# A change to a kernel

A Trainium2 kernel in Tile for eight cores. Each change is traced through the code before it is run; then its result is given, and at the end why.

## The reference

~~~python
import jax, jax.numpy as jnp
from jax import lax
import numpy as np
D_MODEL = 2048
BATCH = 1
SEQ = 256
DEPTH = 2
N_A_LAYERS = DEPTH // 2
N_B_LAYERS = DEPTH - N_A_LAYERS
POOL_WINDOWS = (2, 4, 8, 16)
N_POOL_GROUPS = len(POOL_WINDOWS)
POOL_GROUP_DIM = D_MODEL // N_POOL_GROUPS
HEAD_DIM = 128
N_HEADS = D_MODEL // HEAD_DIM
Q_BLOCK = 128
N_GROUPS = 4
EXPERTS_PER_GROUP = 4
N_EXPERTS = N_GROUPS * EXPERTS_PER_GROUP
TOP_K_IN_GROUP = 2
D_FF_EXPERT = D_MODEL // 4
EPS = 1e-6
kernel_name = "hybrid_pool_stickbreak_hmoe"
def rmsnorm(x, g):
    xf = x.astype(jnp.float32)
    y = xf * lax.rsqrt(jnp.mean(xf * xf, axis=-1, keepdims=True) + EPS)
    return (y * g.astype(jnp.float32)).astype(x.dtype)
def pool_mixer(x, pool_w, pool_scale):
    B, S, D = x.shape
    xf = x.reshape(B, S, N_POOL_GROUPS, POOL_GROUP_DIM).astype(jnp.float32)
    csum = jnp.cumsum(xf, axis=1)
    pos = jnp.arange(S)
    outs = []
    for gi, w in enumerate(POOL_WINDOWS):
        c = csum[:, :, gi]
        c_prev = jnp.pad(c, ((0, 0), (w, 0), (0, 0)))[:, :S]
        cnt = jnp.minimum(pos + 1, w).astype(jnp.float32)[None, :, None]
        outs.append((c - c_prev) / cnt - xf[:, :, gi])
    pooled = jnp.stack(outs, axis=2).astype(x.dtype)
    y = jnp.einsum("bsgc,gcd->bsgd", pooled, pool_w).reshape(B, S, D)
    return y * pool_scale
def head_rms(x, g):
    xf = x.astype(jnp.float32)
    y = xf * lax.rsqrt(jnp.mean(xf * xf, axis=-1, keepdims=True) + EPS)
    return (y * g.astype(jnp.float32)).astype(x.dtype)
def shared_kv(h, kv_norm, w_kv, k_norm):
    B, S, D = h.shape
    kv = rmsnorm(h, kv_norm) @ w_kv
    k, v = jnp.split(kv, 2, axis=-1)
    k = head_rms(k.reshape(B, S, N_HEADS, HEAD_DIM), k_norm)
    v = v.reshape(B, S, N_HEADS, HEAD_DIM)
    return k.transpose(0, 2, 1, 3), v.transpose(0, 2, 1, 3)
def stick_breaking(q, k, v):
    S = q.shape[2]
    scale = HEAD_DIM ** -0.5
    outs = []
    for b0 in range(0, S, Q_BLOCK):
        n_k = b0 + Q_BLOCK
        qb = q[:, :, b0:n_k]
        kb = k[:, :, :n_k]
        vb = v[:, :, :n_k]
        z = jnp.einsum("bhqd,bhkd->bhqk", qb, kb).astype(jnp.float32) * scale
        t_pos = b0 + jnp.arange(Q_BLOCK)
        s_pos = jnp.arange(n_k)
        causal = s_pos[None, :] < t_pos[:, None]
        log_keep = jnp.where(causal, jax.nn.log_sigmoid(-z), 0.0)
        after = lax.cumsum(log_keep, axis=3, reverse=True) - log_keep
        a = jnp.where(causal, jnp.exp(jax.nn.log_sigmoid(z) + after), 0.0)
        outs.append(jnp.einsum("bhqk,bhkd->bhqd", a.astype(vb.dtype), vb))
    return jnp.concatenate(outs, axis=2)
def stick_breaking_layer(x, k, v, w_q, q_norm, w_o):
    B, S, D = x.shape
    q = head_rms((x @ w_q).reshape(B, S, N_HEADS, HEAD_DIM), q_norm)
    o = stick_breaking(q.transpose(0, 2, 1, 3), k, v)
    return o.transpose(0, 2, 1, 3).reshape(B, S, D) @ w_o
def hier_moe(x, w_grp, b_grp, w_rt, b_rt, w_gate, w_up, w_down):
    B, S, D = x.shape
    T = B * S
    xt = x.reshape(T, D)
    grp_logits = (xt @ w_grp + b_grp).astype(jnp.float32)
    grp_prob = jax.nn.softmax(grp_logits, axis=-1)
    g_idx = jnp.argmax(grp_logits, axis=-1)
    g_w = jnp.take_along_axis(grp_prob, g_idx[:, None], axis=-1)
    exp_logits = (jnp.einsum("td,gde->tge", xt, w_rt) + b_rt).astype(jnp.float32)
    sel = jnp.take_along_axis(exp_logits, g_idx[:, None, None], axis=1)[:, 0]
    top_v, top_i = lax.top_k(sel, TOP_K_IN_GROUP)
    top_w = jax.nn.softmax(top_v, axis=-1) * g_w
    within = jnp.sum(jax.nn.one_hot(top_i, EXPERTS_PER_GROUP, dtype=jnp.float32)
                     * top_w[..., None], axis=1)
    gate = (jax.nn.one_hot(g_idx, N_GROUPS, dtype=jnp.float32)[:, :, None]
            * within[:, None, :]).reshape(T, N_EXPERTS).astype(x.dtype)
    h = jax.nn.silu(jnp.einsum("td,edf->tef", xt, w_gate)) * jnp.einsum("td,edf->tef", xt, w_up)
    y = jnp.einsum("tef,efd->td", h * gate[:, :, None], w_down)
    return y.reshape(B, S, D)
def setup_float32(seed: int = 0) -> dict:
    key = jax.random.key(0)
    ks = jax.random.split(key, 20)
    f32 = jnp.float32
    D, C, HD, F = D_MODEL, POOL_GROUP_DIM, HEAD_DIM, D_FF_EXPERT
    def nrm(k, shape, fan_in):
        return jax.random.normal(k, shape, f32) * fan_in ** -0.5
    def gain(k, shape):
        return 1.0 + 0.05 * jax.random.normal(k, shape, f32)
    return {
        "x": jax.random.normal(ks[0], (BATCH, SEQ, D), f32),
        "norm_mix": gain(ks[1], (DEPTH, D)),
        "norm_ffn": gain(ks[2], (DEPTH, D)),
        "pool_w": nrm(ks[3], (N_A_LAYERS, N_POOL_GROUPS, C, C), C),
        "pool_scale": gain(ks[4], (N_A_LAYERS, D)),
        "kv_norm": gain(ks[5], (D,)),
        "w_kv": nrm(ks[6], (D, 2 * D), D),
        "k_norm": gain(ks[7], (HD,)),
        "w_q": nrm(ks[8], (N_B_LAYERS, D, D), D),
        "q_norm": gain(ks[9], (N_B_LAYERS, HD)),
        "w_o": nrm(ks[10], (N_B_LAYERS, D, D), D),
        "moe_w_grp": nrm(ks[11], (DEPTH, D, N_GROUPS), D),
        "moe_b_grp": 0.01 * jax.random.normal(ks[12], (DEPTH, N_GROUPS), f32),
        "moe_w_rt": nrm(ks[13], (DEPTH, N_GROUPS, D, EXPERTS_PER_GROUP), D),
        "moe_b_rt": 0.01 * jax.random.normal(ks[14], (DEPTH, N_GROUPS, EXPERTS_PER_GROUP), f32),
        "moe_w_gate": nrm(ks[15], (DEPTH, N_EXPERTS, D, F), D),
        "moe_w_up": nrm(ks[16], (DEPTH, N_EXPERTS, D, F), D),
        "moe_w_down": nrm(ks[17], (DEPTH, N_EXPERTS, F, D), F),
    }
def reference_float32(x, norm_mix, norm_ffn, pool_w, pool_scale, kv_norm, w_kv, k_norm,
              w_q, q_norm, w_o, moe_w_grp, moe_b_grp, moe_w_rt, moe_b_rt,
              moe_w_gate, moe_w_up, moe_w_down):
    h = x
    k = v = None
    for i in range(DEPTH):
        if i < N_A_LAYERS:
            h = h + pool_mixer(rmsnorm(h, norm_mix[i]), pool_w[i], pool_scale[i])
        else:
            j = i - N_A_LAYERS
            if j == 0:
                k, v = shared_kv(h, kv_norm, w_kv, k_norm)
            h = h + stick_breaking_layer(rmsnorm(h, norm_mix[i]), k, v,
                                         w_q[j], q_norm[j], w_o[j])
        h = h + hier_moe(rmsnorm(h, norm_ffn[i]), moe_w_grp[i], moe_b_grp[i],
                         moe_w_rt[i], moe_b_rt[i], moe_w_gate[i], moe_w_up[i],
                         moe_w_down[i])
    return h
_drawn_inputs = setup_float32
def setup_float32(seed=0):
    import zlib
    import numpy as np
    out = dict(_drawn_inputs(seed))
    spreads = {}
    factors = {'k_norm': 3.891, 'q_norm': 3.918, 'moe_b_grp': 5.177, 'moe_b_rt': 4.401}
    for name, (base, spread) in spreads.items():
        noise = np.random.default_rng([zlib.crc32(name.encode()), seed]).standard_normal(out[name].shape)
        drawn = base * np.exp(spread * noise) if base else spread * noise
        out[name] = __import__('jax').numpy.asarray(drawn.astype(out[name].dtype))
    for name, factor in factors.items():
        out[name] = (out[name] * factor).astype(out[name].dtype)
    return out
def setup_inputs():
    return {k: jnp.asarray(v).astype(jnp.bfloat16) for k, v in setup_float32(0).items()}
def reference(**inputs):
    out = reference_float32(**{k: v.astype(jnp.float32) for k, v in inputs.items()})
    return jax.tree.map(lambda v: v.astype(jnp.bfloat16), out)
~~~

## The kernel

This version passes the check below. Parts that the changes do not touch are left out, as marked.

~~~python
import numpy as np
import concourse.bass as bass
from concourse import mybir
from concourse.libnrt import ArmIdentity
from concourse.replica_groups import get_dma_mask_from_physical
F32 = mybir.dt.float32
F16 = mybir.dt.float16
B16 = mybir.dt.bfloat16
ALU = mybir.AluOpType
ACT = mybir.ActivationFunctionType
AX = mybir.AxisListType
EPS = 1e-6
D = 2048
CAP = 64
GROUPS = [list(range(8))]
ALL = ("core_a", "core_b", "hbm")
SYNC = mybir.DependencyInfo(mybir.DependencyClass.Sync, mybir.DependencyReason.DATA)
NOSYNC = mybir.DependencyInfo(mybir.DependencyClass.NoSync, mybir.DependencyReason.DATA)
LNEXP = "natural_log_exp_and_others"
SILU = "silu_and_others"
def input_shard_spec():
    return {
        "pool_w": (None, ("core_a", "core_b"), None, "hbm"),
        "pool_scale": (None, ALL),
        "w_q": (None, None, ALL),
        "w_o": (None, None, ALL),
        "moe_w_grp": (None, ALL, None),
        "moe_w_rt": (None, None, ALL, None),
        "moe_w_gate": (None, ALL, None, None),
        "moe_w_up": (None, ALL, None, None),
        "moe_w_down": (None, ALL, None, None),
    }
# ... lines 33 to 50 left out
def kernel(tc, ins, outs):
# ... lines 52 to 59 left out
    ET = mybir.EngineType
# ... lines 61 to 66 left out
    ):
        def psum(dt=F32, n=512):
            return pp.tile([128, n], dt, name="bank", tag="bank")
        mm = nc.tensor.matmul
        turn = [0]
        def collective(**kw):
            turn[0] += 1
            return tc.collective(replica_groups=GROUPS, stream="s%d" % (turn[0] % 4), **kw)
        def warm(n):
            ps = psum()
            for _ in range(n):
                mm(ps[:, 0:512], lhsT=ones16[:], rhs=cf16[:, 0:512], start=True, stop=True)
        queue = []
        def wload(shape, src, gate=None):
            t = ring.tile(shape, B16, name="wt", tag="w")
            d = nc.sync.dma_start(out=t[:], in_=src)
            if len(queue) >= 3:
                tc.add_manual_dep(d.ins, queue[-3].ins.name, SYNC, reason="depth")
            if gate is not None:
                tc.add_manual_dep(d.ins, gate.ins.name, SYNC, reason="gate")
            queue.append(d)
            return t
        def moe_item(it):
            l, c, e, k = it
            if k == "d":
                return [128, 2048], ins["moe_w_down"][l, e, c * 128 : (c + 1) * 128, :]
            nm = "moe_w_gate" if k == "g" else "moe_w_up"
            return [128, 4, 512], ins[nm][l, e, c * 512 : (c + 1) * 512, :].rearrange("(k p) f -> p k f", p=128)
        def attn_item(it):
            base, hlf = it
            rows = slice(hlf * 1024, (hlf + 1) * 1024)
            src = {
                "q": lambda: ins["w_q"][0, rows, :],
                "k": lambda: ins["w_kv"][rows, bass.ds(pid * 256, 256)],
                "v": lambda: ins["w_kv"][rows, bass.ds(pid * 256 + 2048, 256)],
                "o": lambda: ins["w_o"][0, rows, :],
            }[base]()
            return [128, 8, 256], src.rearrange("(k p) c -> p k c", p=128)
        W = {}
        def load(items, gate=None):
            for i, it in enumerate(items):
                shape, src = moe_item(it) if len(it) == 4 else attn_item(it)
                W[it] = wload(shape, src, gate if i == 0 else None)
        def moe_items(l):
            gu = [(l, c, e, k) for c in range(4) for e in range(2) for k in ("g", "u")]
            return gu + [(l, kf, e, "d") for kf in range(4) for e in range(2)]
        attn_items = [(b, h) for b in ("k", "q", "v", "o") for h in range(2)]
        wq = moe_items(0) + attn_items + moe_items(1)
        wpos = [0]
        def feed(n, gate=None):
            load(wq[wpos[0] : wpos[0] + n], gate)
            wpos[0] += n
        sched = tc.manual_schedule(engines={ET.PE, ET.Activation, ET.DVE, ET.SP})
        sched.__enter__()
        xg = cp.tile([128, 2, 512], B16, name="xg")
# ... lines 122 to 124 left out
        cf16 = cp.tile([128, 512 + CAP], F16, name="cf16")
        nc.scalar.dma_start(out=cf16[:], in_=cf_d[:, :])
        band = cp.tile([128, 384], F16, name="band")
        nc.scalar.dma_start(out=band[:], in_=band_d[bass.ds(grp, 1), :, :].rearrange("o p f -> (o p) f"))
        pw = cp.tile([128, 4, 256], B16, name="pw")
        nc.sync.dma_start(out=pw[:], in_=ins["pool_w"][0, 0].rearrange("(k p) d -> p k d", p=128))
        rrow = wk.tile([10, 1024], B16, name="rrow", tag="pf")
        nc.scalar.dma_start(out=rrow[0:8, :], in_=ins["moe_w_rt"].rearrange("l g d n -> (l g) (d n)"))
        nc.scalar.dma_start(out=rrow[8:10, :], in_=ins["moe_w_grp"].rearrange("l d n -> l (d n)"))
        vr = cp.tile([72, 128], B16, name="vr")
# ... lines 135 to 140 left out
        nc.sync.dma_start(out=vr[71:72, :], in_=ins["q_norm"][:, :])
        tab0 = nc.scalar.preload_act_table_set(LNEXP)
        feed(1)
        id16 = cf16[:, 0:128]
        tri16 = cf16[:, 256:384]
        mask16 = cf16[:, 384:512]
        iota16 = cf16[:, 512:]
        onesf = cp.tile([128, 128], F32, name="onesf")
        nc.vector.memset(onesf[:], 1.0)
        negones = cp.tile([128, 128], F32, name="negones")
        nc.vector.memset(negones[:], -1.0)
        ones16 = cp.tile([128, 128], F16, name="ones16")
        nc.vector.memset(ones16[:], 1.0)
        onesb = cp.tile([128, 128], B16, name="onesb")
        nc.vector.memset(onesb[:], 1.0)
        epst = cp.tile([128, 1], F32, name="epst")
        nc.vector.memset(epst[:], EPS)
        omax = cp.tile([128, 2], F32, name="omax")
        ovf = cp.tile([1, 1], mybir.dt.int32, name="ovf")
        xo = cp.tile([128, 2, 256], B16, name="xo")
        nc.vector.tensor_copy(xo[:], xg[:, :, bass.ds(par * 256, 256)])
        ssp = wk.tile([128, 2], F32, name="ssp")
        for tt in range(2):
            jk = wk.tile([128, 256], B16, name="jk", bufs=2)
            gate = nc.scalar.activation(jk[:], xo[:, tt, :], ACT.Square, accum_out=ssp[:, tt : tt + 1])
        ssa = wk.tile([128, 8, 2], F32, name="ssa")
        with collective(shared_outs=[ssa[:]], sems=1) as cc:
            (r,) = cc.sems
            inc = cc.remote_dma_broadcast_einops(ssa[:], ssp[:], remote_sem=r, repeat="R p f -> S p R f")
            cc.wait_inc(r, inc, acquire=[ssa[:]])
        feed(4, gate)
        brow = cp.tile([1, 2, 20], B16, name="brow")
        nc.gpsimd.dma_start(out=brow[:, :, 0:4], in_=ins["moe_b_grp"].rearrange("(o l) n -> o l n", o=1))
        nc.gpsimd.dma_start(out=brow[:, :, 4:20], in_=ins["moe_b_rt"].rearrange("(o l) g e -> o l (g e)", o=1))
        grow = cp.tile([1, 2, 256], B16, name="grow")
        nc.gpsimd.dma_start(out=grow[:], in_=ins["norm_ffn"][:, bass.ds(pid * 256, 256)].rearrange("(o l) d -> o l d", o=1))
        idb = cp.tile([128, 128], B16, name="idb")
        nc.vector.tensor_copy(idb[:], id16)
        cf = cp.tile([128, 256], F32, name="cf")
        nc.vector.tensor_copy(cf[:], cf16[:, 0:256])
        identf = cf[:, 0:128]
        negtri = cf[:, 128:256]
        xtp = psum().rearrange("p (j t) -> p j t", j=2)
        for j in range(2):
            for tt in range(2):
                mm(xtp[:, j, tt * 128 : (tt + 1) * 128], lhsT=xo[:, tt, j * 128 : (j + 1) * 128], rhs=idb[:], start=True, stop=True)
        xT = wk.tile([128, 2, 256], F32, name="xT", tag="xT")
        nc.vector.tensor_copy(xT[:], xtp)
        vps = psum(B16, 128)
        nc.tensor.transpose(vps[:, 0:72], vr[:], idb[0:72, 0:72])
        vc = cp.tile([128, 72], F32, name="vc")
        nc.vector.tensor_copy(vc[:], vps[:, 0:72])
        gqk = cp.tile([128, 1], F32, name="gqk")
        nc.vector.scalar_tensor_tensor(out=gqk[:], in0=vc[:, 70:71], scalar=128.0 ** -0.5, in1=vc[:, 71:72], op0=ALU.mult, op1=ALU.mult)
        gob = cp.tile([128, 2, 2], F32, name="gob")
        wr = cp.tile([128, 2, 2, 20], F32, name="wr")
        rps = psum(B16, 1024)[:, 0:80].rearrange("p (j n r) -> p j n r", j=2, n=4)
        for j in range(2):
            for n in range(4):
# ... lines 200 to 206 left out
        ssx = wk.tile([128, 2], F32, name="ssx")
        nc.vector.tensor_reduce(out=ssx[:], in_=ssa[:].rearrange("p r c -> p c r"), axis=AX.X, op=ALU.add)
        lnx = cp.tile([128, 2], F32, name="lnx")
        nc.scalar.activation(lnx[:], ssx[:], ACT.Ln, bias=epst[:], scale=1.0 / D)
        rx = cp.tile([128, 2], F32, name="rx")
        nc.scalar.activation(rx[:], lnx[:], ACT.Exp, scale=-0.5)
        xn = wk.tile([128, 2, 512], F16, name="xn", tag="xn")
        nc.vector.tensor_scalar(out=xn[:, 0, :], in0=xg[:, 0, :], scalar1=rx[:, 0:1], scalar2=None, op0=ALU.mult)
        nc.scalar.activation(xn[:, 1, :], xg[:, 1, :], ACT.Copy, scale=rx[:, 1:2])
        pf = wk.tile([128, 4, 256], F16, name="pf", tag="pf")
# ... lines 217 to 219 left out
        for c in range(4):
            mm(plp[c][:, 128:256], lhsT=xn[:, 1, c * 128 : (c + 1) * 128], rhs=band[:, 256:384], start=False, stop=True)
            if c % 2 == 0:
                nc.vector.tensor_scalar(out=pf[:, c, :], in0=plp[c][:, 0:256], scalar1=vc[:, c : c + 1], scalar2=None, op0=ALU.mult)
            else:
                nc.scalar.activation(pf[:, c, :], plp[c][:, 0:256], ACT.Copy, scale=vc[:, c : c + 1])
        yp = [psum() for _ in range(2)]
        h0 = cp.tile([128, 2, 256], F32, name="h0")
        for j in range(2):
            for c in range(4):
                mm(yp[j][:, 0:256], lhsT=pw[:, c, j * 128 : (j + 1) * 128], rhs=pf[:, c, :], start=(c == 0), stop=(c == 3))
            nc.vector.scalar_tensor_tensor(out=h0[:, j, :], in0=yp[j][:, 0:256], scalar=vc[:, 4 + j : 5 + j], in1=xT[:, j, :], op0=ALU.mult, op1=ALU.add)
        bbf = cp.tile([128, 2, 20], F32, name="bbf")
        gob_row = cp.tile([128, 2, 256], B16, name="gob_row")
        bps = psum()
        mm(bps[:, 0:40], lhsT=onesb[0:1, :], rhs=brow[:].rearrange("o l n -> o (l n)"), start=True, stop=True)
        gps = psum()
        mm(gps[:, 0:512], lhsT=onesb[0:1, :], rhs=grow[:].rearrange("o l d -> o (l d)"), start=True, stop=True)
        nc.vector.tensor_copy(bbf[:], bps[:, 0:40].rearrange("p (l n) -> p l n", l=2))
        nc.scalar.copy(gob_row[:], gps[:, 0:512].rearrange("p (l d) -> p l d", l=2))
        def diag_bcast(col2, dst):
            dg = wk.tile([128, 256], F32, name="dg")
            for tt in range(2):
                nc.vector.tensor_scalar(out=dg[:, tt * 128 : (tt + 1) * 128], in0=identf, scalar1=col2[:, tt : tt + 1], scalar2=None, op0=ALU.mult)
            ps = psum()
            mm(ps[:, 0:256], lhsT=onesf[:], rhs=dg[:], start=True, stop=True)
            return lambda: nc.vector.tensor_copy(dst, ps[:, 0:256])
        def bc(ap2, n):
            return ap2.unsqueeze(2).to_broadcast([128, 2, n])
        def moe_send(l, hT, s_col, st, hook=None):
            lp = psum()
            tp = psum()
            def logits(j):
                for tt in range(2):
                    mm(lp[:, tt * 20 : tt * 20 + 20], lhsT=hT[:, j, tt * 128 : (tt + 1) * 128], rhs=wr[:, l, j, :], start=(j == 0 and tt == 0), stop=(j == 1), skip_group_check=True)
            def flip(j):
                for tt in range(2):
                    nc.tensor.transpose(tp[:, tt * 256 + j * 128 : tt * 256 + (j + 1) * 128], hT[:, j, tt * 128 : (tt + 1) * 128], identf)
            logits(0)
            flip(0)
            flip(1)
            logits(1)
            plg = wk.tile([128, 2, 21], F32, name="plg")
            for tt in range(2):
                jk = wk.tile([128, 256], B16, name="jk", bufs=2)
                nc.scalar.activation(jk[:], tp[:, tt * 256 : (tt + 1) * 256], ACT.Square, accum_out=plg[:, tt, 20:21])
            g1 = nc.vector.tensor_copy(plg[:, :, 0:20], lp[:, 0:40].rearrange("p (a b) -> p a b", a=2))
            pu_ = wk.tile([128, 512], F16, name="pu_")
            for tt in range(2):
                g2 = nc.vector.scalar_tensor_tensor(out=pu_[:, tt * 256 : (tt + 1) * 256], in0=tp[:, tt * 256 : (tt + 1) * 256], scalar=s_col[:, tt : tt + 1], in1=gob_row[:, l, :], op0=ALU.mult, op1=ALU.mult)
            evl = wk.tile([128, 8, 42], F32, name="evl")
            ev = big.tile([128, 8, 512], F16, name="ev", tag="A", bufs=2)
            with collective(shared_outs=[evl[:], ev[:]], sems=2) as cc:
                ra, rb = cc.sems
                ia = cc.remote_dma_broadcast_einops(evl[:], plg[:].rearrange("p a b -> p (a b)"), remote_sem=ra, repeat="R p f -> S p R f")
                ib = cc.remote_dma_broadcast_einops(ev[:], pu_[:], remote_sem=rb, repeat="R p f -> S p R f")
                cc.wait_inc(ra, ia, acquire=[evl[:]])
                cc.wait_inc(rb, ib, acquire=[ev[:]])
            st.update(evl=evl, ev=ev)
            if hook is not None:
                hook(g1, g2)
        def moe_route(l, s_ln, st):
            lg = wk.tile([128, 2, 21], F32, name="lg")
            nc.vector.tensor_reduce(out=lg[:].rearrange("p a b -> p (a b)"), in_=st["evl"][:].rearrange("p r c -> p c r"), axis=AX.X, op=ALU.add)
            lnh = wk.tile([128, 2], F32, name="lnh", bufs=2)
            nc.scalar.activation(lnh[:], lg[:, :, 20], ACT.Ln, bias=epst[:], scale=1.0 / D)
            rinv = wk.tile([128, 2], F32, name="rinv", bufs=2)
            nc.scalar.activation(rinv[:], lnh[:], ACT.Exp, scale=-0.5)
            dl = wk.tile([128, 2], F32, name="dl")
            nc.vector.tensor_tensor(out=dl[:], in0=lnh[:], in1=s_ln[:], op=ALU.subtract)
            rp = wk.tile([128, 2], F32, name="rp", bufs=2)
            nc.scalar.activation(rp[:], dl[:], ACT.Exp, scale=-0.5)
            lo = wk.tile([128, 2, 20], F32, name="lo")
            for tt in range(2):
                nc.vector.scalar_tensor_tensor(out=lo[:, tt, :], in0=lg[:, tt, 0:20], scalar=rinv[:, tt : tt + 1], in1=bbf[:, l, :], op0=ALU.mult, op1=ALU.add)
            mg = wk.tile([128, 2], F32, name="mg")
            nc.vector.tensor_reduce(out=mg[:], in_=lo[:, :, 0:4], axis=AX.X, op=ALU.max)
            gs = wk.tile([128, 2, 4], F32, name="gs")
            nc.vector.tensor_tensor(out=gs[:], in0=lo[:, :, 0:4], in1=bc(mg[:], 4), op=ALU.subtract)
            t1 = wk.tile([128, 2, 16], F32, name="t1")
            mx = wk.tile([128, 2, 8], F32, name="mx")
            for tt in range(2):
                nc.vector.scalar_tensor_tensor(
                    out=t1[:, tt, :].rearrange("p (g e) -> p g e", g=4), in0=gs[:, tt, :].unsqueeze(2).to_broadcast([128, 4, 4]), scalar=1e30,
                    in1=lo[:, tt, 4:20].rearrange("p (g e) -> p g e", g=4), op0=ALU.mult, op1=ALU.add)
            for tt in range(2):
                nc.vector.max(out=mx[:, tt, :], in_=t1[:, tt, :])
            mk = wk.tile([128, 2, 16], F16, name="mk")
            nc.vector.tensor_tensor(out=mk[:], in0=t1[:], in1=bc(mx[:, :, 1], 16), op=ALU.is_ge)
            qp = psum()
            mm(qp[:, 0:16], lhsT=tri16, rhs=mk[:, 0, :], start=True, stop=True)
            mm(qp[:, 16:32], lhsT=tri16, rhs=mk[:, 1, :], start=True, stop=False)
            mm(qp[:, 16:32], lhsT=ones16[:], rhs=mk[:, 0, :], start=False, stop=True)
            if l == 1:
                warm(3)
            rpm = wk.tile([128, 2, 2], F32, name="rpm")
            nc.vector.tensor_tensor(out=rpm[:], in0=mk[:, :, bass.ds(pid * 2, 2)], in1=bc(rp[:], 2), op=ALU.mult)
            dm = wk.tile([128, 2], F32, name="dm")
            nc.vector.tensor_tensor(out=dm[:], in0=mx[:, :, 1], in1=mx[:, :, 0], op=ALU.subtract)
            poso = wk.tile([128, 2, 2], F32, name="poso")
            nc.vector.tensor_copy(poso[:], qp[:, 0:32].rearrange("p (a b) -> p a b", a=2)[:, :, bass.ds(pid * 2, 2)])
            ge = wk.tile([128, 2, 4], F32, name="ge")
            nc.scalar.activation(ge[:], gs[:], ACT.Exp)
            e2 = wk.tile([128, 2], F32, name="e2")
            nc.scalar.activation(e2[:], dm[:], ACT.Exp)
            st.update(lnh=lnh, rinv=rinv, t1=t1, mx=mx, mk=mk, qp=qp, rpm=rpm, poso=poso, ge=ge, e2=e2)
        def moe_gather(st, rnd=0):
            if rnd:
                nc.vector.tensor_scalar(out=st["poso"][:], in0=st["poso"][:], scalar1=float(CAP), scalar2=None, op0=ALU.subtract)
            P = wk.tile([128, 2, 2 * CAP], F16, name="P")
            for tt in range(2):
                for e in range(2):
                    nc.vector.tensor_scalar(out=P[:, tt, e * CAP : (e + 1) * CAP], in0=iota16, scalar1=st["poso"][:, tt, e : e + 1], scalar2=st["rpm"][:, tt, e : e + 1], op0=ALU.is_equal, op1=ALU.mult)
            xe = wk.tile([128, 16, 128], F16, name="xe")
            ev = st["ev"]
            for k4 in range(4):
                gp = psum().rearrange("p (k s) -> p k s", k=4)
                for k in range(4):
                    kt = k4 * 4 + k
                    for tt in range(2):
                        c0 = tt * 256 + (kt % 2) * 128
                        mm(gp[:, k, :], lhsT=ev[:, kt // 2, c0 : c0 + 128], rhs=P[:, tt, :], start=(tt == 0), stop=(tt == 1))
                if k4 % 2 == 0:
                    nc.vector.tensor_copy(xe[:, k4 * 4 : k4 * 4 + 4, :], gp)
                else:
                    nc.scalar.copy(xe[:, k4 * 4 : k4 * 4 + 4, :], gp)
            st["xe"] = xe
            nc.scalar.preload_act_table_set(SILU)
        def moe_weights(l, st):
            mk, mx, t1, e2, qp = st["mk"], st["mx"], st["t1"], st["e2"], st["qp"]
            mm(qp[:, 32:48], lhsT=ones16[:], rhs=mk[:, 0, :], start=True, stop=False)
            mm(qp[:, 32:48], lhsT=ones16[:], rhs=mk[:, 1, :], start=False, stop=True)
            sg = wk.tile([128, 2], F32, name="sg")
            nc.vector.tensor_reduce(out=sg[:], in_=st["ge"][:], axis=AX.X, op=ALU.add)
            w1 = wk.tile([128, 2], F32, name="w1")
            nc.vector.scalar_tensor_tensor(out=w1[:], in0=e2[:], scalar=1.0, in1=sg[:], op0=ALU.add, op1=ALU.mult)
            nc.vector.reciprocal(w1[:], w1[:])
            w2 = wk.tile([128, 2], F32, name="w2")
            nc.vector.tensor_tensor(out=w2[:], in0=w1[:], in1=e2[:], op=ALU.mult)
            nc.vector.tensor_tensor(out=w1[:], in0=w1[:], in1=w2[:], op=ALU.subtract)
            oh1 = wk.tile([128, 2, 16], F32, name="oh1")
            nc.vector.tensor_tensor(out=oh1[:], in0=t1[:], in1=bc(mx[:, :, 0], 16), op=ALU.is_ge)
            nc.vector.tensor_tensor(out=oh1[:], in0=oh1[:], in1=bc(w1[:], 16), op=ALU.mult)
            g16 = wk.tile([128, 2, 16], F32, name="g16")
            nc.vector.tensor_tensor(out=g16[:], in0=mk[:], in1=bc(w2[:], 16), op=ALU.mult)
            gh = wk.tile([128, 2, 16], F16, name="gh")
            nc.vector.tensor_tensor(out=gh[:], in0=g16[:], in1=oh1[:], op=ALU.add)
            ph = wk.tile([128, 2, 16], F16, name="ph")
            nc.vector.tensor_copy(ph[:].rearrange("p a b -> p (a b)"), qp[:, 0:32])
            nc.vector.tensor_reduce(out=omax[:, l : l + 1], in_=qp[:, 32:48], axis=AX.X, op=ALU.max)
            st.update(gh=gh, ph=ph)
        def moe_spread(st, rnd=0):
            if rnd:
                nc.vector.tensor_scalar(out=st["ph"][:], in0=st["ph"][:], scalar1=float(CAP), scalar2=None, op0=ALU.subtract)
            Pa = wk.tile([128, 2, 16, CAP], F16, name="Pa")
            for tt in range(2):
                nc.vector.tensor_tensor(out=Pa[:, tt], in0=iota16.unsqueeze(1).to_broadcast([128, 16, CAP]), in1=st["ph"][:, tt, :].unsqueeze(2).to_broadcast([128, 16, CAP]), op=ALU.is_equal)
                nc.vector.tensor_tensor(out=Pa[:, tt], in0=Pa[:, tt], in1=st["gh"][:, tt, :].unsqueeze(2).to_broadcast([128, 16, CAP]), op=ALU.mult)
            st["Pa"] = Pa
        def moe_ffn(l, st, hook3=None, kf_major=False):
            xe, Pa = st["xe"], st["Pa"]
            G, U = psum(), psum()
            def gu(kt, lo_, hi_):
                for bank, key in ((G, "g"), (U, "u")):
                    for e in range(2):
                        es = slice(e * CAP, (e + 1) * CAP)
                        mm(bank[es, lo_:hi_], lhsT=xe[:, kt, es], rhs=W[l, kt // 4, e, key][:, kt % 4, lo_:hi_], start=(kt == 0), stop=(kt == 15), skip_group_check=True)
            for kt in range(12):
                gu(kt, 0, 512)
            for hf in range(2):
                for kt in range(12, 16):
                    gu(kt, hf * 256, hf * 256 + 256)
            hh = wk.tile([128, 512], F16, name="hh")
            hhT = wk.tile([128, 4, 128], F16, name="hhT")
            PT = big.tile([128, 8, 256], F16, name="PT")
            def act(hf):
                fs = slice(hf * 256, (hf + 1) * 256)
                sg1 = wk.tile([128, 256], F32, name="sg1", bufs=2)
                nc.scalar.activation(sg1[:], G[:, fs], ACT.Silu)
                nc.vector.tensor_tensor(out=hh[:, fs], in0=sg1[:], in1=U[:, fs], op=ALU.mult)
            def flip(hf):
                htp = psum(F16, 256)
                for f in range(2):
                    nc.tensor.transpose(htp[:, f * 128 : (f + 1) * 128], hh[:, hf * 256 + f * 128 : hf * 256 + (f + 1) * 128], id16)
                nc.vector.tensor_copy(hhT[:, 2 * hf : 2 * hf + 2, :], htp[:].rearrange("p (f s) -> p f s", f=2))
            yds = []
            ye = wk.tile([128, 2, 8, 128], F16, name="ye")
            yr = big.tile([128, 2, 8, 128], F16, name="yr")
            def down(q, kf):
                if kf == 0:
                    yds.append(psum())
                j, S0 = q // 2, (q % 2) * 4
                for e in range(2):
                    es = slice(e * CAP, (e + 1) * CAP)
                    w = W[l, kf, e, "d"][:].rearrange("p (S j i) -> p j S i", S=8, j=2)[:, j, S0 : S0 + 4, :]
                    mm(yds[q][es, :], lhsT=hhT[:, kf, es], rhs=w, start=(kf == 0), stop=(kf == 3))
            def emit(q):
                j, S0 = q // 2, (q % 2) * 4
                dst = ye[:, j, S0 : S0 + 4, :]
                src = yds[q][:].rearrange("p (S i) -> p S i", S=4)
                return nc.vector.tensor_copy(dst, src) if q % 2 == 0 else nc.scalar.copy(dst, src)
            def spread_flip():
                ptps = []
                for R2 in range(2):
                    ptp = psum(F16, 1024).rearrange("p (r t) -> p r t", r=4)
                    for rr in range(4):
                        for tt in range(2):
                            R = R2 * 4 + rr
                            nc.tensor.transpose(ptp[:, rr, tt * 128 : (tt + 1) * 128], Pa[:, tt, 2 * R : 2 * R + 2, :].rearrange("p e s -> p (e s)"), id16)
                    ptps.append(ptp)
                return ptps
# ... lines 431 to 458 left out
            with collective(shared_outs=[yr[:]], sems=2) as cc:
# ... lines 460 to 462 left out
                for j in range(2):
                    cc.wait_inc(cc.sems[j], incs[j], acquire=[yr[:, j]])
            st.update(yr=yr, PT=PT, last=last)
        def combine(st, j, src, dst):
            sp = psum()
            for R in range(8):
                mm(sp[:, 0:256], lhsT=st["yr"][:, j, R, :], rhs=st["PT"][:, R, :], start=(R == 0), stop=(R == 7))
            nc.vector.tensor_tensor(out=dst[:, j, :], in0=sp[:, 0:256], in1=src[:, j, :], op=ALU.add)
        def rounds(l, st, src, dst):
            for rnd in range(256 // CAP):
                load(moe_items(l))
                moe_gather(st, rnd)
                moe_spread(st, rnd)
                moe_ffn(l, st)
                for j in range(2):
                    combine(st, j, src if rnd == 0 else dst, dst)
        ws = {}
        def scale(base, hlf, eng, ks=range(8)):
            t = W[base, hlf]
            gcol = {"k": 38, "q": 54, "v": 38}[base]
# ... lines 483 to 492 left out
        def attn_send(st, hsrc, add, sb0, hook=None):
            h1 = cp.tile([128, 2, 256], F32, name="h1", tag="h1")
            hp = wk.tile([128, 2, 256], F16, name="hp")
            sq = wk.tile([128, 2, 256], F32, name="sq", tag="xT")
# ... lines 497 to 507 left out
            ssm = wk.tile([128, 2], F32, name="ssm")
            nc.vector.tensor_copy(ssm[:], s1p[:, 0:2])
            eh = big.tile([128, 2, 8, 256], F16, name="eh", tag="A", bufs=2)
            ssr = wk.tile([128, 8, 2], F32, name="ssr")
            with collective(shared_outs=[eh[:], ssr[:]], sems=3) as cc:
                incs = [cc.remote_dma_broadcast_einops(eh[:, j], hp[:, j, :], remote_sem=cc.sems[j], repeat="R p f -> S p R f") for j in range(2)]
                incs.append(cc.remote_dma_broadcast_einops(ssr[:], ssm[:], remote_sem=cc.sems[2], repeat="R p f -> S p R f"))
                for j in range(2):
                    cc.wait_inc(cc.sems[j], incs[j], acquire=[eh[:, j]])
                cc.wait_inc(cc.sems[2], incs[2], acquire=[ssr[:]])
            if hook is not None:
                hook(g)
            return h1, eh, ssr
        def attn(eh, ssr, L0, hook=None):
            ss1 = wk.tile([128, 2], F32, name="ss1")
            nc.vector.tensor_reduce(out=ss1[:], in_=ssr[:].rearrange("p r c -> p c r"), axis=AX.X, op=ALU.add)
            L1 = cp.tile([128, 2], F32, name="L1", tag="L1")
            nc.scalar.activation(L1[:], ss1[:], ACT.Ln, bias=epst[:], scale=1.0 / D)
            r1 = cp.tile([128, 2], F32, name="r1", tag="r1")
            dL = wk.tile([128, 2], F32, name="dL")
            nc.vector.tensor_tensor(out=dL[:], in0=L1[:], in1=L0[:], op=ALU.subtract)
            ep = wk.tile([128, 2], F32, name="ep")
            nc.scalar.activation(ep[:], dL[:], ACT.Exp)
            nc.vector.tensor_scalar(out=ep[:], in0=ep[:], scalar1=EPS, scalar2=None, op0=ALU.mult)
            rq = wk.tile([128, 2], F32, name="rq")
            nc.scalar.activation(rq[:], dL[:], ACT.Exp, scale=-0.5)
            nc.scalar.activation(r1[:], L1[:], ACT.Exp, scale=-0.5)
            epb = wk.tile([128, 256], F32, name="epb")
            kT = wk.tile([128, 2, 256], F16, name="kT")
            qT = wk.tile([128, 2, 256], F16, name="qT")
            vt = wk.tile([128, 2, 256], F16, name="vt")
            pb = {}
            def proj(base, h, j):
                if j == 0:
                    pb[base, h] = psum()
                for R in range(8):
                    kt = 2 * R + j
                    mm(pb[base, h][:, 0:256], lhsT=ws[base, kt // 8][:, kt % 8, h * 128 : (h + 1) * 128], rhs=eh[:, j, R, :], start=(j == 0 and R == 0), stop=(j == 1 and R == 7))
            rrs = {}
            def hn1(base, h):
                ps = pb[base, h]
                s2 = wk.tile([128, 256], B16, name="s2", bufs=2)
                nc.scalar.activation(s2[:], ps[:, 0:256], ACT.Square)
                p2 = psum()
                mm(p2[:, 0:256], lhsT=onesb[:], rhs=s2[:], start=True, stop=True)
                rr = wk.tile([128, 256], F32, name="rr", bufs=2)
                nc.vector.scalar_tensor_tensor(out=rr[:], in0=p2[:, 0:256], scalar=1.0 / 128, in1=epb[:], op0=ALU.mult, op1=ALU.add)
                rrs[base, h] = rr
            def hn2(base, h):
                ps, rr = pb[base, h], rrs[base, h]
                nc.scalar.activation(rr[:], rr[:], ACT.Ln)
                nc.scalar.activation(rr[:], rr[:], ACT.Exp, scale=-0.5)
                if base == "k":
                    nc.vector.scalar_tensor_tensor(out=kT[:, h, :], in0=ps[:, 0:256], scalar=gqk[:], in1=rr[:], op0=ALU.mult, op1=ALU.mult)
                else:
                    nc.vector.tensor_tensor(out=qT[:, h, :], in0=ps[:, 0:256], in1=rr[:], op=ALU.mult)
            vb = {}
            def vproj(tt, j):
                if j == 0:
                    vb[tt] = psum()
                for R in range(8):
                    kt = 2 * R + j
                    mm(vb[tt][:, 0:256], lhsT=eh[:, j, R, tt * 128 : (tt + 1) * 128], rhs=ws["v", kt // 8][:, kt % 8, :], start=(kt == 0), stop=(kt == 15))
            def vout(tt):
                nc.scalar.activation(vt[:, tt, :], vb[tt][:, 0:256], ACT.Copy, scale=rq[:, tt : tt + 1])
            op = wk.tile([128, 2, 256], F16, name="op")
            def scores(h):
# ... lines 575 to 579 left out
                a = wk.tile([128, 384], F32, name="za", bufs=2)
# ... lines 581 to 583 left out
                s = wk.tile([128, 384], F32, name="zs", bufs=2)
                nc.vector.scalar_tensor_tensor(out=s[:], in0=z[:, 0:384], scalar=0.0, in1=a[:], op0=ALU.max, op1=ALU.add)
                return z, s
            def cumul(z, s):
                mm(z[:, 0:256], lhsT=negtri, rhs=s[:, 0:256], start=False, stop=False, skip_group_check=True)
                mm(z[:, 128:256], lhsT=negones[:], rhs=s[:, 256:384], start=False, stop=False, skip_group_check=True)
                mm(z[:, 256:384], lhsT=negtri, rhs=s[:, 256:384], start=False, stop=True, skip_group_check=True)
                at = wk.tile([128, 384], F16, name="at", bufs=2)
                nc.scalar.activation(at[:], z[:, 0:384], ACT.Exp)
                return at
            def mix(h, at):
                o = psum()
                mm(o[:, 0:256], lhsT=vt[:, 0, h * 128 : (h + 1) * 128], rhs=at[:, 0:256], start=True, stop=False)
                mm(o[:, 128:256], lhsT=vt[:, 1, h * 128 : (h + 1) * 128], rhs=at[:, 256:384], start=False, stop=True)
                return nc.vector.tensor_copy(op[:, h, :], o[:, 0:256])
# ... lines 599 to 626 left out
            eo = big.tile([128, 2, 8, 256], F16, name="eo", tag="A", bufs=2)
            with collective(shared_outs=[eo[:]], sems=2) as cc:
                incs = [cc.remote_dma_broadcast_einops(eo[:, h], op[:, h, :], remote_sem=cc.sems[h], repeat="R p f -> S p R f") for h in range(2)]
                for h in range(2):
                    cc.wait_inc(cc.sems[h], incs[h], acquire=[eo[:, h]])
            if hook is not None:
                hook(g)
            return eo, L1, r1
        def oproj(eo, h1):
            h2 = cp.tile([128, 2, 256], F32, name="h2", tag="h2")
            hp2 = [psum() for _ in range(2)]
            for h in range(2):
                for j in range(2):
                    for R in range(8):
                        kt = 2 * R + h
                        mm(hp2[j][:, 0:256], lhsT=W["o", kt // 8][:, kt % 8, j * 128 : (j + 1) * 128], rhs=eo[:, h, R, :], start=(h == 0 and R == 0), stop=(h == 1 and R == 7))
                    if h == 1:
                        nc.vector.tensor_tensor(out=h2[:, j, :], in0=hp2[j][:, 0:256], in1=h1[:, j, :], op=ALU.add)
            return h2
        ov = out[0].rearrange("(tt p) (r d) -> p tt r d", p=128, d=256)
        def send_out(of):
            eof = big.tile([128, 2, 8, 256], B16, name="eof", tag="A", bufs=2)
            with collective(shared_outs=[eof[:]], sems=2) as cc:
                incs = []
                for tt in range(2):
                    incs.append(cc.remote_dma_broadcast_einops(eof[:, tt], of[:, tt, :], remote_sem=cc.sems[tt], repeat="R p f -> S p R f"))
                for tt in range(2):
                    cc.wait_inc(cc.sems[tt], incs[tt], acquire=[eof[:, tt]])
                    (nc.sync if tt == 0 else nc.scalar).dma_start(out=ov[:, tt], in_=eof[:, tt])
        def send_root(of, eof):
            cores = {a.logical: a for a in (ArmIdentity(k, n=128) for k in range(128))}
            for tt in range(2):
                nc.sync.dma_start(out=ov[:, tt, 0, :], in_=of[:, tt, :])
            with collective(shared_outs=[eof[:]], sems=2) as cc:
                for arm in tc.SwitchCoreId([ET.Pool], n=128):
                    me = arm.logical % 8
                    root = cores[arm.logical - me].pa
                    if me:
                        mask = get_dma_mask_from_physical(arm.pa.phys, root.phys)
                        for tt in range(2):
                            cc.remote_dma(eof[:, tt, me - 1, :], of[:, tt, :], remote_sem=cc.sems[tt], pid=root.pnc, routing_id=root.rid, dma_engine_mask=mask)
                    else:
                        cc.wait_entry_barrier(synchronizes=[])
                        peers = [cores[arm.logical + r].pa for r in range(1, 8)]
                        n = sum(bin(get_dma_mask_from_physical(p.phys, root.phys)).count("1") for p in peers)
                        for tt in range(2):
                            cc.wait_inc(cc.sems[tt], n, acquire=[eof[:, tt]])
            for tt in range(2):
                (nc.sync if tt == 0 else nc.scalar).dma_start(out=ov[:, tt, 1:8, :], in_=eof[:, tt])
        st = {}
        moe_send(0, h0, rx, st, hook=lambda g1, g2: feed(18, None))
        moe_route(0, lnx, st)
        moe_gather(st)
        sb0 = wk.tile([128, 256], F32, name="sb0")
        diag_bcast(st["rinv"], sb0[:])()
        moe_weights(0, st)
        moe_spread(st)
        feed(3)
        def h3_(g):
            feed(1, g)
            scale("k", 0, "v")
            scale("k", 1, "a")
        moe_ffn(0, st, hook3=h3_)
        def h4_(g):
            feed(3 + 9, g)
            scale("q", 0, "v")
            scale("q", 1, "v")
            scale("v", 0, "v")
            scale("v", 1, "p")
            warm(4)
        h1, eh, ssr = attn_send(st, h0, True, sb0, hook=h4_)
        def h5_(g):
            feed(4, g)
            warm(6)
        eo, L1, r1 = attn(eh, ssr, st["lnh"], hook=h5_)
        h2 = oproj(eo, h1)
        fps = []
        def residual():
            for tt in range(2):
                fp = psum()
                for j in range(2):
                    mm(fp[:, j * 128 : (j + 1) * 128], lhsT=h2[:, j, tt * 128 : (tt + 1) * 128], rhs=identf, start=(j == 0), stop=False, skip_group_check=True)
                fps.append(fp)
        moe_send(1, h2, r1, st, hook=lambda g1, g2: (feed(12, g2), residual(), warm(12)))
# ... lines 711 to 714 left out
        eor = big.tile([128, 2, 7, 256], B16, name="eor", tag="A", bufs=2)
        nc.vector.memset(eor[:], 0.0)
        moe_ffn(1, st, kf_major=True)
        warm(6)
        of = wk.tile([128, 2, 256], B16, name="of")
# ... lines 720 to 729 left out
        om = wk.tile([1, 1], F32, name="om")
# ... lines 731 to 735 left out
        with tc.If(most > CAP):
# ... lines 737 to 741 left out
            sbf = wk.tile([128, 256], F32, name="sb0")
            diag_bcast(st["rinv"], sbf[:])()
            acc = wk.tile([128, 2, 256], F32, name="acc", tag="xn")
# ... lines 745 to 756 left out
            of = wk.tile([128, 2, 256], B16, name="of")
# ... lines 758 to 764 left out
~~~

## The check

Each version is built for the chip and then run in the instruction-level simulator with its race detector on. The run must end, and the outputs must be finite and agree with the reference within bounds. A version can fail by a data race, a semaphore race, a deadlock, NaN or inf, wrong values, a read of memory that it has not written, or a refusal by the build. The simulator fills memory that was never written with NaN and refuses most reads of bytes that still belong to an earlier tile. Tile gives a tile its slot at its first write; tiles of one tag take their slots in the order in which the code first writes them, while other ready work may be reordered; a deadlock over slots is found when the kernel is built. The race detector takes semaphore waits and drains, with what follows from them, as order. Queue order serves between TensorE's matmuls and transposes, except in the row-tile case below; on another engine it does not order a compute instruction's write after an earlier compute instruction's read, whatever the distance. It also counts as data races, when nothing orders them, two engines on one PSUM bank and 32-partition quadrant, reads included; two matmuls from different row tiles of one tiling mode into one bank and quadrant; and two Pool instructions in which different Q7 cores both read or both write the same 16 partitions, the cores being counted from each operand's start partition. A wait on an engine's compute instruction covers its earlier compute instructions. Most reads of SBUF or PSUM bytes last written under another tensor's name are refused, padding included.

## Change 1, to the kernel above

~~~diff
--- before.py
+++ after.py
@@ -155,6 +155,8 @@
         nc.vector.memset(onesb[:], 1.0)
         epst = cp.tile([128, 1], F32, name="epst")
         nc.vector.memset(epst[:], EPS)
+        iotam = cp.tile([128, CAP], F16, name="iotam")
+        nc.vector.tensor_scalar(out=iotam[:], in0=iota16, scalar1=1000.0, scalar2=None, op0=ALU.subtract)
         omax = cp.tile([128, 2], F32, name="omax")
         ovf = cp.tile([1, 1], mybir.dt.int32, name="ovf")
         xo = cp.tile([128, 2, 256], B16, name="xo")
@@ -168,7 +170,7 @@
             (r,) = cc.sems
             inc = cc.remote_dma_broadcast_einops(ssa[:], ssp[:], remote_sem=r, repeat="R p f -> S p R f")
             cc.wait_inc(r, inc, acquire=[ssa[:]])
-        feed(4, gate)
+        feed(7, gate)
         brow = cp.tile([1, 2, 20], B16, name="brow")
         nc.gpsimd.dma_start(out=brow[:, :, 0:4], in_=ins["moe_b_grp"].rearrange("(o l) n -> o l n", o=1))
         nc.gpsimd.dma_start(out=brow[:, :, 4:20], in_=ins["moe_b_rt"].rearrange("(o l) g e -> o l (g e)", o=1))
@@ -246,7 +248,7 @@
             return lambda: nc.vector.tensor_copy(dst, ps[:, 0:256])
         def bc(ap2, n):
             return ap2.unsqueeze(2).to_broadcast([128, 2, n])
-        def moe_send(l, hT, s_col, st, hook=None):
+        def moe_send(l, hT, s_col, st, hook=None, dispatch=False):
             lp = psum()
             tp = psum()
             def logits(j):
@@ -268,13 +270,21 @@
             for tt in range(2):
                 g2 = nc.vector.scalar_tensor_tensor(out=pu_[:, tt * 256 : (tt + 1) * 256], in0=tp[:, tt * 256 : (tt + 1) * 256], scalar=s_col[:, tt : tt + 1], in1=gob_row[:, l, :], op0=ALU.mult, op1=ALU.mult)
             evl = wk.tile([128, 8, 42], F32, name="evl")
-            ev = big.tile([128, 8, 512], F16, name="ev", tag="A", bufs=2)
-            with collective(shared_outs=[evl[:], ev[:]], sems=2) as cc:
-                ra, rb = cc.sems
-                ia = cc.remote_dma_broadcast_einops(evl[:], plg[:].rearrange("p a b -> p (a b)"), remote_sem=ra, repeat="R p f -> S p R f")
-                ib = cc.remote_dma_broadcast_einops(ev[:], pu_[:], remote_sem=rb, repeat="R p f -> S p R f")
-                cc.wait_inc(ra, ia, acquire=[evl[:]])
-                cc.wait_inc(rb, ib, acquire=[ev[:]])
+            if dispatch:
+                ev = None
+                with collective(shared_outs=[evl[:]], sems=1) as cc:
+                    ia = cc.remote_dma_broadcast_einops(evl[:], plg[:].rearrange("p a b -> p (a b)"), remote_sem=cc.sems[0], repeat="R p f -> S p R f")
+                    cc.wait_inc(cc.sems[0], ia, acquire=[evl[:]])
+            else:
+                ev = big.tile([128, 8, 512], F16, name="ev", tag="A", bufs=2)
+                with collective(shared_outs=[evl[:], ev[:]], sems=2) as cc:
+                    ra, rb = cc.sems
+                    ia = cc.remote_dma_broadcast_einops(evl[:], plg[:].rearrange("p a b -> p (a b)"), remote_sem=ra, repeat="R p f -> S p R f")
+                    ib = cc.remote_dma_broadcast_einops(ev[:], pu_[:], remote_sem=rb, repeat="R p f -> S p R f")
+                    cc.wait_inc(ra, ia, acquire=[evl[:]])
+                    cc.wait_inc(rb, ib, acquire=[ev[:]])
+            st.clear()
+            st.update(pu=pu_)
             st.update(evl=evl, ev=ev)
             if hook is not None:
                 hook(g1, g2)
@@ -322,7 +332,7 @@
             nc.scalar.activation(ge[:], gs[:], ACT.Exp)
             e2 = wk.tile([128, 2], F32, name="e2")
             nc.scalar.activation(e2[:], dm[:], ACT.Exp)
-            st.update(lnh=lnh, rinv=rinv, t1=t1, mx=mx, mk=mk, qp=qp, rpm=rpm, poso=poso, ge=ge, e2=e2)
+            st.update(rp=rp, lnh=lnh, rinv=rinv, t1=t1, mx=mx, mk=mk, qp=qp, rpm=rpm, poso=poso, ge=ge, e2=e2)
         def moe_gather(st, rnd=0):
             if rnd:
                 nc.vector.tensor_scalar(out=st["poso"][:], in0=st["poso"][:], scalar1=float(CAP), scalar2=None, op0=ALU.subtract)
@@ -344,6 +354,37 @@
                 else:
                     nc.scalar.copy(xe[:, k4 * 4 : k4 * 4 + 4, :], gp)
             st["xe"] = xe
+            nc.scalar.preload_act_table_set(SILU)
+        def moe_dispatch(st, hook=None):
+            mk, qp, pu_ = st["mk"], st["qp"], st["pu"]
+            ph = wk.tile([128, 2, 16], F16, name="ph")
+            nc.vector.scalar_tensor_tensor(out=ph[:], in0=mk[:], scalar=-1000.0, in1=qp[:, 0:32].rearrange("p (a b) -> p a b", a=2), op0=ALU.mult, op1=ALU.add)
+            Pa = wk.tile([128, 2, 16, CAP], F16, name="Pa")
+            up = wk.tile([128, 512], F16, name="up", tag="hh")
+            gps = [[psum() for _ in range(2)] for _ in range(2)]
+            xs = wk.tile([128, 8, 2, 128], F16, name="xs", tag="ye")
+            for tt in range(2):
+                nc.scalar.activation(up[:, tt * 256 : (tt + 1) * 256], pu_[:, tt * 256 : (tt + 1) * 256], ACT.Copy, scale=st["rp"][:, tt : tt + 1])
+                nc.vector.tensor_tensor(out=Pa[:, tt], in0=iotam[:].unsqueeze(1).to_broadcast([128, 16, CAP]), in1=ph[:, tt, :].unsqueeze(2).to_broadcast([128, 16, CAP]), op=ALU.is_equal)
+            for tt in range(2):
+                for half in range(2):
+                    for j in range(2):
+                        mm(gps[half][j][:, 0:512], lhsT=up[:, tt * 256 + j * 128 : tt * 256 + (j + 1) * 128], rhs=Pa[:, tt, half * 8 : (half + 1) * 8, :].rearrange("p e s -> p (e s)"), start=(tt == 0), stop=(tt == 1))
+            for half in range(2):
+                for j in range(2):
+                    dst = xs[:, half * 4 : half * 4 + 4, j, :]
+                    src = gps[half][j][:, 0:512].rearrange("p (S i) -> p S i", S=4)
+                    if j == 0:
+                        g = nc.vector.tensor_copy(dst, src)
+                    else:
+                        nc.scalar.copy(dst, src)
+            xe = wk.tile([128, 16, 128], F16, name="xe")
+            with collective(shared_outs=[xe[:]], sems=1) as cc:
+                inc = cc.remote_dma_broadcast_einops(xe[:].rearrange("p (R j) s -> p R (j s)", j=2), xs[:].rearrange("p S j s -> p S (j s)"), remote_sem=cc.sems[0], rearrange="R p S f -> S p R f")
+                cc.wait_inc(cc.sems[0], inc, acquire=[xe[:]])
+            if hook is not None:
+                hook(g)
+            st.update(xe=xe, Pa=Pa)
             nc.scalar.preload_act_table_set(SILU)
         def moe_weights(l, st):
             mk, mx, t1, e2, qp = st["mk"], st["mx"], st["t1"], st["e2"], st["qp"]
@@ -364,16 +405,20 @@
             nc.vector.tensor_tensor(out=g16[:], in0=mk[:], in1=bc(w2[:], 16), op=ALU.mult)
             gh = wk.tile([128, 2, 16], F16, name="gh")
             nc.vector.tensor_tensor(out=gh[:], in0=g16[:], in1=oh1[:], op=ALU.add)
-            ph = wk.tile([128, 2, 16], F16, name="ph")
-            nc.vector.tensor_copy(ph[:].rearrange("p a b -> p (a b)"), qp[:, 0:32])
             nc.vector.tensor_reduce(out=omax[:, l : l + 1], in_=qp[:, 32:48], axis=AX.X, op=ALU.max)
-            st.update(gh=gh, ph=ph)
+            if "Pa" not in st:
+                ph = wk.tile([128, 2, 16], F16, name="ph")
+                nc.vector.tensor_copy(ph[:].rearrange("p a b -> p (a b)"), qp[:, 0:32])
+                st.update(ph=ph)
+            st.update(gh=gh)
         def moe_spread(st, rnd=0):
             if rnd:
                 nc.vector.tensor_scalar(out=st["ph"][:], in0=st["ph"][:], scalar1=float(CAP), scalar2=None, op0=ALU.subtract)
-            Pa = wk.tile([128, 2, 16, CAP], F16, name="Pa")
-            for tt in range(2):
-                nc.vector.tensor_tensor(out=Pa[:, tt], in0=iota16.unsqueeze(1).to_broadcast([128, 16, CAP]), in1=st["ph"][:, tt, :].unsqueeze(2).to_broadcast([128, 16, CAP]), op=ALU.is_equal)
+            new = "ph" in st
+            Pa = wk.tile([128, 2, 16, CAP], F16, name="Pa") if new else st["Pa"]
+            for tt in range(2):
+                if new:
+                    nc.vector.tensor_tensor(out=Pa[:, tt], in0=iota16.unsqueeze(1).to_broadcast([128, 16, CAP]), in1=st["ph"][:, tt, :].unsqueeze(2).to_broadcast([128, 16, CAP]), op=ALU.is_equal)
                 nc.vector.tensor_tensor(out=Pa[:, tt], in0=Pa[:, tt], in1=st["gh"][:, tt, :].unsqueeze(2).to_broadcast([128, 16, CAP]), op=ALU.mult)
             st["Pa"] = Pa
         def moe_ffn(l, st, hook3=None, kf_major=False):
@@ -389,7 +434,7 @@
             for hf in range(2):
                 for kt in range(12, 16):
                     gu(kt, hf * 256, hf * 256 + 256)
-            hh = wk.tile([128, 512], F16, name="hh")
+            hh = wk.tile([128, 512], F16, name="hh", tag="hh")
             hhT = wk.tile([128, 4, 128], F16, name="hhT")
             PT = big.tile([128, 8, 256], F16, name="PT")
             def act(hf):
@@ -403,7 +448,7 @@
                     nc.tensor.transpose(htp[:, f * 128 : (f + 1) * 128], hh[:, hf * 256 + f * 128 : hf * 256 + (f + 1) * 128], id16)
                 nc.vector.tensor_copy(hhT[:, 2 * hf : 2 * hf + 2, :], htp[:].rearrange("p (f s) -> p f s", f=2))
             yds = []
-            ye = wk.tile([128, 2, 8, 128], F16, name="ye")
+            ye = wk.tile([128, 2, 8, 128], F16, name="ye", tag="ye")
             yr = big.tile([128, 2, 8, 128], F16, name="yr")
             def down(q, kf):
                 if kf == 0:
@@ -674,9 +719,9 @@
             for tt in range(2):
                 (nc.sync if tt == 0 else nc.scalar).dma_start(out=ov[:, tt, 1:8, :], in_=eof[:, tt])
         st = {}
-        moe_send(0, h0, rx, st, hook=lambda g1, g2: feed(18, None))
+        moe_send(0, h0, rx, st, hook=lambda g1, g2: feed(6, g1), dispatch=True)
         moe_route(0, lnx, st)
-        moe_gather(st)
+        moe_dispatch(st, hook=lambda g: feed(9, g))
         sb0 = wk.tile([128, 256], F32, name="sb0")
         diag_bcast(st["rinv"], sb0[:])()
         moe_weights(0, st)
~~~

### Trace

1. The hunks, in order.
- New `iotam` [128,64] F16, written on DVE from `iota16`.
- `feed(4, gate)` becomes `feed(7, gate)`.
- `moe_send` gains `dispatch`. True sends only `evl` with one semaphore and allocates no `ev`; otherwise as before. `st.clear()` and `pu=pu_` are added.
- `moe_route` also stores `rp`.
- New `moe_dispatch`: `ph`, `Pa`, `up` (tag "hh"), four PSUM banks, `xs` (tag "ye"), and `xe` as the output of a collective.
- `moe_weights` makes `ph` only if "Pa" is not in `st`; `moe_spread` then reuses `Pa`.
- Explicit tags on `hh` and `ye`.
- Layer 0 uses dispatch, with `feed(6, g1)` and `feed(9, g)`.

2. `iotam`: `iota16` is `cf16[:, 512:]`, 64 columns, filled by the DMA above it. Subtracting 1000 gives integers near -1000 to -936. F16 holds every integer of magnitude up to 2048, so they are exact. The operands are SBUF with an immediate, which is legal on DVE. The tile adds 128 bytes.

3. Weight order. The old loads before layer 0's FFN were 1+1+4+18 = 24, then `feed(3)`. The new ones are 1+1+7+6+9 = 24, then `feed(3)`. `wpos` goes 1, 2, 9, 15, 24, 27, as before from 24 on, so every later item matches its use. Could a gate close a cycle? `g1` is the DVE copy of `lp`, and `g` the last DVE copy of `gps[1][0]`. Neither depends on a weight in `W`, so SP waits on work that does not wait on those weight loads. The pressure on the ring before the FFN stays at 27 items.

4. `st.clear()`. Is something erased that is read later? At `moe_send(0)` the dict is empty. At `moe_send(1)` the layer 0 values `yr`, `PT` and `lnh` have already been passed to `attn_send` and `attn`. `L1` and `r1` are separate variables. `moe_send`, `moe_route(1, ...)` and the layer 1 calls after them refill the rest. In the If, `moe_send` with the default path clears "Pa", so `moe_weights` makes `ph` and `moe_spread` has `new` true. Lines 737-741 are left out, but `rounds` needs `st["ev"]`, which only the default path of `moe_send` sets; the main layer 1 call also takes that path, so "Pa" is absent there at `moe_weights`.

5. The one-hot in dispatch: `ph = mk*(-1000) + qp`. A selected token at count q gets q-1000 and matches `iotam` exactly where `iota16` equalled q before. For an unselected token ph = q ≥ 0 and every `iotam` value is negative, so the column is zero. With q = 64 beyond capacity, ph lies past the last entry and the token is dropped, as before. `omax` still records the overflow. One input, `qp`, lies in PSUM and `mk` in SBUF, which is legal: the Trainium skill's PSUM page allows VectorE one PSUM tensor input. `qp[:, 0:32]` was written by three matmul groups in `moe_route` before this read.

6. Scaling. Formerly `P` carried `rpm = mk*rp`. Now `up = pu*rp` per token through a per-partition scale, and `Pa` carries the mask. The product is the same with a slightly different F16 rounding. `rp` is F32 [128,1] per tt and written in `moe_route`. `pu_` is written by DVE for both tt before ACT reads it.

7. Matmuls. tt=0, half=0, j=0: lhsT `up[:, 0:128]`, rhs `Pa[:, 0, 0:8, :]` as 512 columns, start=True, into `gps[0][0]`. Next come [0][1], [1][0], [1][1]. Last: tt=1, half=1, j=1 uses `up[:, 384:512]`, stop=True. Each group has its own bank and 512 F32 are exactly 2 KiB, so no start clears another group's bits. First writes follow the `psum()` order. Live banks are `qp` plus four, and the `diag_bcast` bank makes six of the eight in PSUM; `lp` and `tp` had their last reads earlier. All operands cover 128 partitions, hence there are no separate row tiles.

8. Evacuation. half=0, j=0 goes to DVE, into `xs[:, 0:4, 0, :]`; j=1 to ACT. The two engines read different banks, and the four writes cover S 0..7 with j 0..1, so all of `xs` is written. Column (e,s) of half h is expert h*8+e; as (S,i) it is S' = h*4+S with i = e_local*64+s, giving expert 2S'+e_local. That agrees with `pid * 2` and the ALL sharding of the experts.

9. Collective. The source is [p, S, 256], and the destination `xe` viewed as [p, R, 256] from "(R j) s". R=0 fills kt 0,1; R=3 fills kt 6,7; R=7 fills kt 14,15. `moe_gather` used `ev[:, kt // 2, ...]` with `kt % 2` as j, so kt = 2R+j in both. The pattern "R p S f -> S p R f" is an all-to-all: sender S index to receiver S, landing at R. `cc.wait_inc(..., acquire=[xe[:]])` covers the whole tile before `moe_ffn` reads `xe[:, kt, es]`. A symmetric first use of tag "xe" means no earlier reader is overwritten remotely in layer 0. Layer 1's `moe_gather` writes `xe` after layer 0's receive and FFN reads.

10. Shared tags. `up` is 512*2 = 1024 bytes, the size of `hh`; `xs` is 4096 bytes, the size of `ye`. With one slot, `hh` in `act(0)` waits for the PE reads of `up`, issued before G and U. `ye` in `emit` must wait for the outgoing DMA to finish reading `xs`. Does `wait_inc` on incoming data cover that? Not by itself, since it counts other cores' writes. But `xs` is the traced source of the send, so the tile's release depends on that accessor and the semaphores are Tile's. The send needs nothing from `ye`, therefore no slot cycle arises.

11. `Pa` is rewritten in place by `moe_spread` on DVE after PE read it for dispatch. It is the same tile object, so the write-after-read is tracked. `moe_spread` multiplies the unscaled one-hot by `gh`, which is zero for unselected tokens: the old combine matrix exactly. The left-out part of `moe_ffn` reads `Pa` later, through `spread_flip`.

12. `qp` after dispatch: `moe_weights` writes columns 32:48 with start=True. That clears bits, not data, and `ph` has read 0:32 already; the same-bank accesses are serialised within the tensor. The skipped `ph` copy has no remaining reader while "ph" is absent from `st`.

13. Tag "A" loses layer 0's `ev`: `eh` and `eo` take the two slots, then `ev` of layer 1 waits on `eh`, and `eor` on `eo`. Each earlier tile has its last read before its successor's first write (`eh` in the projections, `eo` in `oproj`). The stream index shifts by one after the extra collective, `"s%d" % (turn % 4)`, and all cores shift alike. The `evl` and `xe` collectives use their own `cc.sems[0]`.

14. Activation tables: Copy precedes the SILU preload on ACT; the skill's ScalarE page says copy is in every set. The layer 0 Exps were all issued before it.

15. No fault remains standing. The riskiest new access is the reuse of the bytes of `xs` by `ye` while the send may be reading them; it is closed by the tracked source `xs[:].rearrange("p S j s -> p S (j s)")` of the remote DMA. Next is the slot layout of `xe`, closed by kt = 2R+j. The forecast is a pass, with some doubt left for the all-to-all form of the remote DMA.

Verdict before the run: it passes the check (chance of passing: 84 in 100).

### Result

The version passed the check.

## Why change 1 passed

A near version gave wrong values:

~~~text
AssertionError: relative error 1.465190e-01 > 2e-2
assert 0.14651896221591557 < 0.02
~~~

From that version to this one:

~~~diff
--- before.py
+++ after.py
@@ -284,4 +284,5 @@
                     cc.wait_inc(ra, ia, acquire=[evl[:]])
                     cc.wait_inc(rb, ib, acquire=[ev[:]])
+            st.clear()
             st.update(pu=pu_)
             st.update(evl=evl, ev=ev)
~~~

The easiest place to break is the dict `st`, which both layers share. In layer 0 `moe_dispatch` stores its tiles with `st.update(xe=xe, Pa=Pa)`, and `moe_spread` then multiplies that `Pa` in place by layer 0's `gh`. The later code uses the mere presence of keys as its switch: `if "Pa" not in st:` in `moe_weights`, and `new = "ph" in st` in `moe_spread`. Layer 1 calls `moe_send(1, h2, r1, st, ...)` with the same dict, so `st.clear()` has to drop the old key first. With it, layer 1 makes `ph` from its own `qp`, and a fresh `Pa` by `is_equal`.

The near version differs by that one line. There `"Pa"` survives, `ph` is never made, `new` is false, and `Pa = ... else st["Pa"]` takes layer 0's weighted matrix and multiplies it by layer 1's `gh`. Layer 1's expert outputs are then combined with layer 0's slots and a product of both layers' weights. All bytes are written and ordered, so the message is a plain mismatch: `relative error 1.465190e-01 > 2e-2`. The rule comes from the code. Layer 1's calls between `moe_send` and `moe_ffn` are in left-out lines that the change does not touch, so they cannot call the new `moe_dispatch`. Their order still follows from the version that passed: after the clear `moe_ffn` reads `st["Pa"]`, which only `moe_spread` can then set, and `moe_spread` reads `st["gh"]`, which only `moe_weights` sets. The near version on a chip: not run.

The trace in hindsight. The forecast was right. Step 4 decided it: it notes that the main layer 1 call takes the default path, "so "Pa" is absent there at `moe_weights`". It asks mainly what the clear erases, and step 15 ranks `xs` and `xe` as riskier.

Steps 2 and 5 do not fit together: "-1000 to -936" against capacity ending before q = 64. A zero-based table of 64 entries ends at 63 - 1000 = -937. The table's values are in lines that are not printed. Step 5 also miscounts: the three matmuls that write `qp[:, 0:32]` form two accumulation groups, since the third adds to the second with `start=False`; nothing turns on it. Step 10 rests on unseen builder tracking of the send's source. The counts of 24 loads, 1024 and 4096 bytes recompute correctly. The simulator pass settles for this run the all-to-all layout and the reuse of tags "hh" and "ye".

To carry over. When a change makes the presence of a key in a dict shared by two layers choose a code path, follow every key from the first layer into the second and find the line that removes it.
